# A change to a kernel

A Trainium2 kernel in Tile for eight cores. Each change is traced through the code before it is run; then its result is given, and at the end why.

## The inputs

From the reference program:

~~~python
D_MODEL = 2048
BATCH = 1
SEQ = 512
DEPTH = 1
PLE_DIM = 256
HEAD_DIM = 128
ATTN_HEADS = 8
RET_HEADS = 8
ATTN_WIDTH = ATTN_HEADS * HEAD_DIM
RET_WIDTH = RET_HEADS * HEAD_DIM
MIX_WIDTH = ATTN_WIDTH + RET_WIDTH
IN_COLS = 3 * ATTN_WIDTH + 4 * RET_WIDTH
D_FF = -(-(8 * D_MODEL) // (3 * 256)) * 256
MOBA_BLOCK = 256
MOBA_TOPK = 3
MOBA_Q_CHUNK = 32
RET_CHUNK = 128
ROPE_THETA = 10000.0
RMS_EPS = 1e-6
NEG_INF = -1e30
kernel_name = "hymba_moba_retnet_hybrid_layer"
_drawn_inputs = setup_float32
def setup_float32(seed: int = 0) -> dict:
    key = jax.random.key(0)
    ks = jax.random.split(key, 20)
    f32 = jnp.float32
    nrm = lambda k, shape, fan: jax.random.normal(k, shape, f32) * (fan ** -0.5)
    gain = lambda k, shape: 1.0 + 0.05 * jax.random.normal(k, shape, f32)
    return {
        "x": jax.random.normal(ks[0], (BATCH, SEQ, D_MODEL), f32),
        "p": jax.random.normal(ks[1], (DEPTH, BATCH, SEQ, PLE_DIM), f32),
        "g_mix": gain(ks[2], (DEPTH, D_MODEL)),
        "w_in": nrm(ks[3], (DEPTH, D_MODEL, IN_COLS), D_MODEL),
        "q_norm": gain(ks[4], (DEPTH, HEAD_DIM)),
        "k_norm": gain(ks[5], (DEPTH, HEAD_DIM)),
        "g_ret": gain(ks[6], (DEPTH, RET_WIDTH)),
        "w_o": nrm(ks[7], (DEPTH, MIX_WIDTH, D_MODEL), MIX_WIDTH),
        "g_ffn": gain(ks[8], (DEPTH, D_MODEL)),
        "w_gate": nrm(ks[9], (DEPTH, D_MODEL, D_FF), D_MODEL),
        "w_up": nrm(ks[10], (DEPTH, D_MODEL, D_FF), D_MODEL),
        "w_down": nrm(ks[11], (DEPTH, D_FF, D_MODEL), D_FF),
        "g_ple": gain(ks[12], (DEPTH, D_MODEL)),
        "w_ple_gate": nrm(ks[13], (DEPTH, D_MODEL, D_MODEL), D_MODEL),
        "b_ple_gate": 0.01 * jax.random.normal(ks[14], (DEPTH, D_MODEL), f32),
        "w_ple_proj": nrm(ks[15], (DEPTH, PLE_DIM, D_MODEL), PLE_DIM),
    }
def setup_float32(seed=0):
    import zlib
    import numpy as np
    out = dict(_drawn_inputs(seed))
    spreads = {}
    factors = {'q_norm': 8.0, 'k_norm': 8.0, 'g_ret': 2.746, 'g_ple': 23.881, 'b_ple_gate': 200.0}
    for name, (base, spread) in spreads.items():
        noise = np.random.default_rng([zlib.crc32(name.encode()), seed]).standard_normal(out[name].shape)
        drawn = base * np.exp(spread * noise) if base else spread * noise
        out[name] = __import__('jax').numpy.asarray(drawn.astype(out[name].dtype))
    for name, factor in factors.items():
        out[name] = (out[name] * factor).astype(out[name].dtype)
    return out
def setup_inputs():
    return {k: jnp.asarray(v).astype(jnp.bfloat16) for k, v in setup_float32(0).items()}
~~~

## The kernel

This version passes the check below.

~~~python
import numpy as np
from concourse import bass, mybir
GROUPS = [list(range(8))]
ALL = ("core_a", "core_b", "hbm")
BF = mybir.dt.bfloat16
F32 = mybir.dt.float32
ACT = mybir.ActivationFunctionType
ALU = mybir.AluOpType
AXX = mybir.AxisListType.X
P = 128
NT = 4
EPS = 1e-6
NEG = -1e30
def input_shard_spec():
    return {
        "x": (None, None, ALL),
        "w_in": (None, None, ALL),
        "g_mix": (None, ALL),
        "w_o": (None, None, ALL),
        "w_gate": (None, None, ALL),
        "w_up": (None, None, ALL),
        "w_down": (None, ALL, None),
        "w_ple_gate": (None, None, ALL),
        "w_ple_proj": (None, None, ALL),
        "g_ffn": (None, ALL),
        "g_ple": (None, ALL),
        "b_ple_gate": (None, ALL),
        "g_ret": (None, ALL),
    }
def _rope_tables():
    pos = np.arange(512, dtype=np.float32)
    fa = np.power(np.float32(10000.0), -np.arange(0, 128, 2, dtype=np.float32) / np.float32(128))
    fr = np.power(np.float32(10000.0), -np.linspace(0.0, 1.0, 64, dtype=np.float32))
    out = []
    for f in (fa, fr):
        ang = (pos[:, None] * f[None, :].astype(np.float32)).astype(np.float32)
        out += [np.cos(ang), np.sin(ang)]
    tab = np.stack(out, axis=1).astype(np.float32)
    return np.ascontiguousarray(tab.reshape(NT, P, 4 * 64).transpose(1, 0, 2).reshape(P, -1))
def _consts():
    q = np.arange(P)
    mask = np.where(q[None, :] > q[:, None], np.float32(NEG), np.float32(0.0))
    h = np.arange(8, dtype=np.float32)
    lg = np.log(1.0 - np.power(2.0, -5.0 - h)).astype(np.float32)
    lg = np.broadcast_to(lg, (P, 8)).copy().view(np.uint16).view(mybir.dt.np(BF))
    return np.concatenate([np.concatenate([np.eye(P, dtype=np.float32), mask], axis=1).astype(mybir.dt.np(BF)), lg], axis=1)
def kernel(tc, ins, outs):
    nc = tc.nc
    v, s, pe, sp = nc.vector, nc.scalar, nc.tensor, nc.sync
    out = outs[0][0]
    x = ins["x"][0]
    rope_d = nc.inline_tensor(_rope_tables(), name="rope_tab")
    const_d = nc.inline_tensor(_consts(), name="const_tab")
    from contextlib import ExitStack
    with ExitStack() as es:
        wp = es.enter_context(tc.sbuf_pool(name="weights", bufs=1))
        wsh = es.enter_context(tc.sbuf_pool(name="wshared", bufs=16))
        cp = es.enter_context(tc.sbuf_pool(name="consts", bufs=1))
        w1 = es.enter_context(tc.sbuf_pool(name="work1", bufs=1))
        wk = es.enter_context(tc.sbuf_pool(name="work", bufs=2))
        bg = es.enter_context(tc.sbuf_pool(name="big", bufs=10))
        ps = es.enter_context(tc.psum_pool(name="psum", bufs=8))
        def big(shape, dt=BF):
            return bg.tile(shape, dt, name="big", tag="big")
        def bank(dt=F32):
            return ps.tile([P, 512 if dt == F32 else 1024], dt, name="bank", tag="bank")
        order = [[("x", 0), ("x", 1), ("z", 0), ("z", 1), ("x", 2), ("mix", 0)], [("z", 2), ("x1", 0), ("mix", 1)], [("x1", 1), ("z", 3), ("mix", 2)],
                 [("rs", 0)], [("x1", 2), ("x2", 0), ("mix", 3)], [("rs", 1)], [("x1", 3), ("o", 0), ("x2", 1)], [("rs", 2)],
                 [("o", 1), ("x2", 2)], [("aa", 0), ("aa", 1), ("xh", 0), ("xh", 1), ("st", 3), ("o", 2), ("o", 3)]]
        opened = {}
        def open_next():
            if not order or order[0][0][0] == "rs":
                return
            dsts = [[big([P, 8, {"o": 256, "mix": 256, "aa": 128, "z": 128, "xh": 128, "st": 1}.get(kind, 258)], F32 if kind in ("z", "st") else BF)
                     for _ in range(2 if (kind, t) == ("x", 2) else 1)] for kind, t in order[0]]
            cm = tc.collective(replica_groups=GROUPS, shared_outs=[d_[:] for dst in dsts for d_ in dst], sems=len(dsts))
            cc = cm.__enter__()
            for key, dst, sem in zip(order[0], dsts, cc.sems):
                opened[key] = [cm, cc, dst, sem, 0]
        def send(kind, t, *srcs):
            e = opened[kind, t]
            how = {"rearrange": "R p S f -> S p R f"} if kind in ("aa", "z") else {"repeat": "R p f -> S p R f"}
            e[4] = sum(e[1].remote_dma_broadcast_einops(d_[:], src, remote_sem=e[3], **how) for d_, src in zip(e[2], srcs))
        def recv(kind, t):
            cm, cc, dst, sem, inc = opened.pop((kind, t))
            cc.wait_inc(sem, inc, acquire=[d_[:] for d_ in dst])
            if not opened:
                cm.__exit__(None, None, None)
                order.pop(0)
                open_next()
            return dst if len(dst) > 1 else dst[0]
        def gather(kind, t, src):
            send(kind, t, src)
            return recv(kind, t)
        def reduce_scatter(t, dst, src):
            assert order.pop(0) == [("rs", t)]
            with tc.collective(replica_groups=GROUPS, shared_outs=[dst], shared_ins=[src], sems=1) as cc:
                (recv,) = cc.sems
                inc = cc.remote_dma_broadcast_einops(dst, src, remote_sem=recv, reduce="R p S n -> S p n", op=ALU.add)
                cc.wait_inc(recv, inc, acquire=[dst], acquire_for_writing=[src])
            open_next()
        xown = cp.tile([P, NT, 256], BF, name="xown")
        sp.dma_start(out=xown[:], in_=x.rearrange("(t p) c -> p t c", p=P))
        cst = cp.tile([P, 272], BF, name="cst")
        s.dma_start(out=cst[:], in_=const_d[:, :])
        gv = cp.tile([8, P], BF, name="gv")
        gvm = cp.tile([2, P], BF, name="gvm")
        sp.dma_start(out=gvm[:], in_=ins["g_mix"][0].rearrange("(k p) -> k p", p=P))
        warm_in = cp.tile([P, 1], F32, name="warm_in")
        v.memset(warm_in[:], 0.0)
        s.activation(warm_in[:], warm_in[:], ACT.Square)
        qkg = cp.tile([P, 2, P], BF, name="qkg")
        bple = cp.tile([P, 256], BF, name="bple")
        win = [wsh.tile([P, 7, P], BF, name="wsh", tag="wsh") for k in range(16)]
        wv = ins["w_in"][0].rearrange("(k p) (s c) -> k p s c", p=P, s=7)
        paced, win_dma = [], []
        SYNC = mybir.DependencyInfo(mybir.DependencyClass.Sync, mybir.DependencyReason.DATA)
        def load(dst, src, depth=5):
            i = sp.dma_start(out=dst, in_=src)
            i = getattr(i, "ins", i)
            if len(paced) >= depth:
                tc.add_manual_dep(i, paced[-depth].name, SYNC, reason="pace the bulk loads")
            paced.append(i)
            return i
        for k in range(16):
            win_dma.append(load(win[k][:], wv[k], 3 if k < 6 else 4))
            if k == 10:
                for r, n in enumerate(("g_ffn", "g_ple")):
                    sp.dma_start(out=gv[2 * r : 2 * r + 2, :], in_=ins[n][0].rearrange("(k p) -> k p", p=P))
                sp.dma_start(out=gv[4:5, :], in_=ins["g_ret"][:, :])
        rope = cp.tile([P, NT, 2, 2, 64], F32, name="rope")
        rope2 = rope[:].rearrange("p t a b f -> p (t a b f)")
        apid, vpid = s.partition_id(), v.partition_id()
        asend = {j: ((apid * 7 + j) & 7) * P for j in range(7)}
        vsend = {j: ((vpid * 7 + j) & 7) * P for j in (3, 4, 5, 6, 7)}
        arecv = {i: ((((apid + (i + 1)) >> 3) + i) & 7) * P for i in range(7)}
        vrecv = {i: ((((vpid + (i + 1)) >> 3) + i) & 7) * P for i in range(2)}
        wo = [wp.tile([P, 4, 256], BF, name=f"wo{i}") for i in range(4)]
        wgu = [wp.tile([P, 2, 704], BF, name=f"wgu{k}") for k in range(16)]
        decay = cp.tile([P, NT, P], F32, name="decay")
        def load_mid():
            i = load(rope2[:, 0:256], rope_d[:, 0:256], 4)
            tc.add_manual_dep(i, last_copy[0].name, SYNC, reason="these loads behind the first exchange of heads")
            sp.dma_start(out=qkg[:, 0, :], in_=ins["q_norm"][0].partition_broadcast(P))
            sp.dma_start(out=qkg[:, 1, :], in_=ins["k_norm"][0].partition_broadcast(P))
            wov = ins["w_o"][0].rearrange("(k p) c -> p k c", p=P)
            for i in range(4):
                load(wo[i][:], wov[:, 4 * i : 4 * i + 4, :], 4)
                if i == 1:
                    load(rope2[:, 256:512], rope_d[:, 256:512], 4)
            for a, n in enumerate(("w_gate", "w_up")):
                if a == 1:
                    load(rope2[:, 512:768], rope_d[:, 512:768])
                for k in range(16):
                    load(wgu[k][:, a, :], ins[n][0][k * P : (k + 1) * P, :], 4 + a)
            load(rope2[:, 768:1024], rope_d[:, 768:1024])
        wtl = [wp.tile([P, P], BF, name=f"wtl{k}") for k in range(16)]
        def build_tail(a):
            for k in range(16):
                nc.gpsimd.tensor_copy(wtl[k][:, 64 * a : 64 * a + 64], wgu[k][:, a, 640:704])
        rel = decay
        def build_rel():
            nc.gpsimd.iota(rel[:], [[-P, NT], [1, P]], base=P * (NT - 1), channel_multiplier=-1, allow_small_or_imprecise_dtypes=True)
            nc.gpsimd.affine_select(rel[:, NT - 1, :], rel[:, NT - 1, :], [[1, P]], ALU.is_ge, 1e6, base=0, channel_multiplier=-1)
        def build_decay():
            lg = cp.tile([P, 2], F32, name="lg")
            v.memset(lg[:, 1:2], -0.5 * float(np.log(128.0)))
            s.copy(lg[:, 0:1], cst[:, 256:272].bitcast(F32)[:, bass.ds(apid, 1)])
            s.activation(decay[:].rearrange("p a c -> p (a c)"), rel[:].rearrange("p a c -> p (a c)"), ACT.Exp, bias=lg[:, 1:2], scale=lg[:, 0:1])
        wd = {}
        wd5 = [wp.tile([P, 1024], BF, name=f"wd5_{g}") for g in range(2)]
        for g in range(2):
            nc.gpsimd.memset(wd5[g][64:128, :], 0.0)
        def load_late():
            for g in range(2):
                for k in range(6):
                    n = P if k < 5 else 64
                    w = wd5[g] if k == 5 else wsh.tile([P, 1024], BF, name="wsh", tag="wsh")
                    wd[k, g] = w
                    load(w[0:n, :], ins["w_down"][0][k * P : k * P + n, g * 1024 : (g + 1) * 1024])
            for i in range(4):
                w = wsh.tile([P, 4, 256], BF, name="wsh", tag="wsh")
                wpg.append(w)
                load(w[:], wpv[:, 4 * i : 4 * i + 4, :])
            load(bple[:], ins["b_ple_gate"][0].partition_broadcast(P))
            load(pin[:], ins["p"][0, 0].rearrange("(t p) c -> p t c", p=P))
            load(wpj[:], ins["w_ple_proj"][0].rearrange("(k p) c -> p k c", p=P))
        pin = cp.tile([P, NT, 256], BF, name="pin")
        wpj = wp.tile([P, 2, 256], BF, name="wpj")
        wpg = []
        wpv = ins["w_ple_gate"][0].rearrange("(k p) c -> p k c", p=P)
        idb = cst[:, 0:P]
        msk = cst[:, P : 2 * P]
        mcol = cp.tile([P, 1], BF, name="mcol")
        v.memset(mcol[:], 1.0 / 2048.0)
        onb = cp.tile([P, P], BF, name="onb")
        v.memset(onb[:], 1.0)
        gT = cp.tile([P, 7], F32, name="gT")
        gmix, gffn, gple, gret = gT[:, 0:2], gT[:, 2:4], gT[:, 4:6], gT[:, 6:7]
        def gains(lo, n, src):
            gp = bank(BF)
            pe.transpose(gp[:, 0:n], src[0:n, :], idb[0:n, 0:n])
            v.tensor_copy(gT[:, lo : lo + n], gp[:, 0:n])
        idf = cp.tile([P, P], F32, name="idf")
        ms = cp.tile([P, NT], F32, name="ms")
        rxs = cp.tile([P, NT], F32, name="rxs")
        rx = [rxs[:, i : i + 1] for i in range(NT)]
        hT = {}
        I32 = mybir.dt.int32
        def rsqrt(o, i, between=()):
            other = list(between)
            def gap():
                if other:
                    other.pop(0)()
            n = i.shape[1]
            h = wk.tile([P, 4], F32, name="nwh")
            y = wk.tile([P, 4], F32, name="nwy")
            y2 = wk.tile([P, 4], F32, name="nwz")
            hh, yy, zz = h[:, 0:n], y[:, 0:n], y2[:, 0:n]
            v.tensor_scalar(hh, i, EPS, -0.5, ALU.add, ALU.mult)
            gap()
            v.tensor_scalar(yy.bitcast(I32), hh.bitcast(I32), 1, -1, ALU.logical_shift_right, ALU.bitwise_xor)
            gap()
            v.tensor_scalar(yy.bitcast(I32), yy.bitcast(I32), float(0x9EF759E0), None, ALU.add)
            gap()
            for it in range(2):
                for c in range(n):
                    cc = slice(c, c + 1)
                    v.scalar_tensor_tensor(y2[:, cc], y[:, cc], h[:, cc], y[:, cc], ALU.mult, ALU.mult)
                gap()
                v.scalar_tensor_tensor(o if it == 1 else yy, zz, 1.5, yy, ALU.add, ALU.mult)
                if it == 0:
                    gap()
            while other:
                gap()
        def stage_x(t, after=None):
            pay = w1.tile([P, 258], BF, name=f"pay0_{t}")
            jk = wk.tile([P, 256], BF, name="jk0")
            tp = bank(BF)
            for b in range(2):
                pe.transpose(tp[:, b * P : (b + 1) * P], xown[:, t, b * P : (b + 1) * P], idb)
            if t == 0:
                gains(0, 2, gvm)
            s.activation(jk[:], xown[:, t, :], ACT.Square, scale=2048.0**-0.5, accum_out=ms[:, t : t + 1])
            for b in range(2):
                v.tensor_scalar(pay[:, b * P : (b + 1) * P], tp[:, b * P : (b + 1) * P], gmix[:, b : b + 1], None, ALU.mult)
            e = nc.gpsimd if after is not None else v
            i = e.tensor_copy(pay[:, 256:257], ms[:, t : t + 1])
            if after is not None:
                tc.add_manual_dep(getattr(i, "ins", i), after.name, SYNC, reason="this exchange behind the loads that come first")
            e.tensor_tensor(pay[:, 257:258], ms[:, t : t + 1], pay[:, 256:257], ALU.subtract)
            return pay
        def stat_x(m, t):
            for i in range(2):
                v.tensor_reduce(m[:, i : i + 1], hT[t + i][:, :, 256:258], mybir.AxisListType.XY, ALU.add)
        zall, zpay, last_copy = {}, {}, {}
        def own_slot(pf, start, j):
            at = pf[:, bass.ds(start, P)]
            return bass.AP(tensor=at.tensor, offset=at.offset, ap=[list(d) for d in at.ap], runtime_checks=at.runtime_checks,
                           dep_tracking_offset=pf[:, j * P : (j + 1) * P].offset)
        def stage_a(t):
            za, zb = bank(), bank()
            pay = big([P, 8, P], F32)
            zpay[t] = pay
            pf = pay[:].rearrange("p a b -> p (a b)")
            v.memset(own_slot(pf, vsend[7], 7), 0.0)
            for k in range(16):
                st, sp_ = k == 0, k == 15
                hk = hT[t][:, k // 2, (k % 2) * P : (k % 2 + 1) * P]
                pe.matmul(za[:, 0:512], hk, win[k][:, 0:4, :], start=st, stop=sp_)
                pe.matmul(zb[:, 0:384], hk, win[k][:, 4:7, :], start=st, stop=sp_)
                yield
            for j in (4, 0, 5, 1, 6, 2, 3):
                src = za[:, j * P : (j + 1) * P] if j < 4 else zb[:, (j - 4) * P : (j - 3) * P]
                if t == 0 and j > 2:
                    i = v.tensor_scalar(own_slot(pf, vsend[j], j), src, rx[t], None, ALU.mult)
                    last_copy[0] = getattr(i, "ins", i)
                else:
                    s.activation(own_slot(pf, asend[j], j), src, ACT.Copy, scale=rx[t])
            yield
            if t:
                send("z", t, pay[:])
            zall[t] = recv("z", t)
        qkT = [cp.tile([P, 4, P], BF, name=f"qkT{t}") for t in range(NT)]
        vv = [cp.tile([P, 2, P], BF, name=f"vv{t}") for t in range(NT)]
        mixall = {}
        def stage_b(t):
            z = zall[t][:].rearrange("p a b -> p (a b)")
            n = t + 1
            def sec(i, where=arecv):
                return z[:, bass.ds(where[i], P)]
            m2 = wk.tile([P, 2], F32, name="m2")
            jk = wk.tile([P, 2, P], BF, name="jk")
            za_s = w1.tile([P, 2, P], F32, name="za_s")
            za_r = w1.tile([P, 2, P], F32, name="za_r")
            ma_, mr_ = [w1.tile([P, 2, 2, 64], F32, name=f"mb{kind}") for kind in range(2)]
            zr_s = w1.tile([P, 2, P], F32, name="zr_s")
            for h in range(2):
                s.activation(jk[:, h, :], sec(h), ACT.Square, scale=128.0**-0.5, accum_out=m2[:, h : h + 1])
            s.copy(zr_s[:, 0, :], sec(3))
            s.copy(zr_s[:, 1, :], sec(4))
            s.copy(vv[t][:, 1, :], sec(5))
            s.copy(vv[t][:, 0, :], sec(2))
            zg = wk.tile([P, P], F32, name="zg")
            s.activation(zg[:], sec(6), ACT.Copy, scale=0.5)
            sl = wk.tile([P, P], F32, name="sl")
            s.activation(sl[:], zg[:], ACT.Tanh)
            qk = wk.tile([P, 4, P], BF, name="qk")
            def rope_steps(kind, z_, m_, dst, e):
                z4 = z_[:].rearrange("p h (a f) -> p (h a) f", a=2)
                m4 = m_[:].rearrange("p h a f -> p (h a) f")
                zz = z_[:].rearrange("p h (a f) -> p h a f", a=2)
                dd = dst.rearrange("p h (a f) -> p h a f", a=2)
                cos, sin = [rope[:, t, kind, i, :].unsqueeze(1).to_broadcast([P, 4, 64]) for i in range(2)]
                return [lambda: e.tensor_tensor(m4, z4, sin, ALU.mult), lambda: e.tensor_tensor(z4, z4, cos, ALU.mult),
                        lambda: e.tensor_tensor(dd[:, :, 0, :], zz[:, :, 0, :], m_[:, :, 1, :], ALU.subtract),
                        lambda: e.tensor_tensor(dd[:, :, 1, :], zz[:, :, 1, :], m_[:, :, 0, :], ALU.add)]
            steps = rope_steps(1, zr_s, mr_, qk[:, 2:4, :], nc.gpsimd)
            for step in steps[:3]:
                step()
            yield
            sqk = wk.tile([P, 2], F32, name="sqk")
            for h in range(2):
                v.tensor_tensor(za_s[:, h, :], sec(h, vrecv), qkg[:, h, :], ALU.mult)
            rsqrt(sqk[:], m2[:], rope_steps(0, za_s, ma_, za_r[:], v))
            for h in range(2):
                v.tensor_scalar(qk[:, h, :], za_r[:, h, :], sqk[:, h : h + 1], None, ALU.mult)
            rope_steps(1, zr_s, mr_, qk[:, 2:4, :], v)[3]()
            yield
            tp = bank(BF)
            for h in range(4):
                pe.transpose(tp[:, h * P : (h + 1) * P], qk[:, h, :], idb)
            v.tensor_copy(qkT[t][:].rearrange("p a b -> p (a b)"), tp[:, 0:512])
            yield
            R = bank()
            for j in range(n):
                pe.matmul(R[:, j * P : (j + 1) * P], qkT[j][:, 3, :], qkT[t][:, 2, :], start=True, stop=True)
            S = bank()
            for j in range(n):
                pe.matmul(S[:, j * P : (j + 1) * P], qkT[t][:, 0, :], qkT[j][:, 1, :], start=True, stop=j < t)
            pe.matmul(S[:, t * P : n * P], idb, msk, start=False, stop=True)
            nm = wk.tile([P, 2], F32, name="nm")
            v.tensor_reduce(nm[:, 0:1], S[:, 0 : n * P], AXX, ALU.max, negate=True)
            v.tensor_scalar(nm[:, 1:2], nm[:, 0:1], 128.0**-0.5, None, ALU.mult)
            pf = w1.tile([P, 512], F32, name="pf")
            l = wk.tile([P, 2], F32, name="l")
            s.activation(pf[:, 0 : n * P], S[:, 0 : n * P], ACT.Exp, bias=nm[:, 1:2],
                         scale=128.0**-0.5, accum_out=l[:, 0:1])
            pr = wk.tile([P, 512], BF, name="pr")
            v.tensor_tensor(pr[:, 0 : n * P], R[:, 0 : n * P],
                            decay[:, NT - n :, :].rearrange("p a b -> p (a b)"), ALU.mult)
            yield
            rr = bank()
            for j in range(n):
                pe.matmul(rr[:, 0:P], pr[:, j * P : (j + 1) * P], vv[j][:, 1, :], start=j == 0, stop=j == t)
            mr = wk.tile([P, 4], F32, name="mr")
            s.activation(jk[:, 0, :], rr[:, 0:P], ACT.Square, scale=128.0**-0.5, accum_out=mr[:, 0:1])
            v.reciprocal(l[:, 1:2], l[:, 0:1])
            pb = wk.tile([P, 512], BF, name="pb")
            v.tensor_scalar(pb[:, 0 : n * P], pf[:, 0 : n * P], l[:, 1:2], None, ALU.mult)
            yield
            pt = bank(BF)
            for j in range(n):
                pe.transpose(pt[:, j * P : (j + 1) * P], pb[:, j * P : (j + 1) * P], idb)
            pts = wk.tile([P, 512], BF, name="pts")
            s.copy(pts[:, 0 : n * P], pt[:, 0 : n * P])
            v.scalar_tensor_tensor(sl[:], sl[:], 1.0, zg[:], ALU.add, ALU.mult)
            rm = mr[:, 3:4]
            rsqrt(rm, mr[:, 0:1])
            ro = wk.tile([P, P], BF, name="ro")
            v.scalar_tensor_tensor(ro[:], rr[:, 0:P], rm, sl[:], ALU.mult, ALU.mult)
            yield
            aT = bank()
            for j in range(n):
                pe.matmul(aT[:, 0:P], vv[j][:, 0, :], pts[:, j * P : (j + 1) * P], start=j == 0, stop=j == t)
            rT = bank(BF)
            pe.transpose(rT[:, 0:P], ro[:], idb)
            mix = wk.tile([P, 2, P], BF, name="mix")
            v.tensor_copy(mix[:, 0, :], aT[:, 0:P])
            v.tensor_scalar(mix[:, 1, :], rT[:, 0:P], gret, None, ALU.mult)
            send("mix", t, mix[:].rearrange("p a b -> p (a b)"))
            yield
            mixall[t] = recv("mix", t)
        def stat_rows(t, sq, pay):
            st = bank()
            for b in range(2):
                pe.matmul(st[:, 0:1], sq[:, b, :], mcol[:], start=b == 0, stop=b == 1)
            v.tensor_copy(pay[:, 256:257], st[:, 0:1])
            v.tensor_tensor(pay[:, 257:258], st[:, 0:1], pay[:, 256:257], ALU.subtract)
        def token_scale(recv, name):
            m = wk.tile([P, 2], F32, name=name + "m")
            mh = wk.tile([P, 1], F32, name=name + "h")
            ml = wk.tile([P, 1], F32, name=name + "l")
            mb16 = wk.tile([P, 1], BF, name=name + "b")
            v.tensor_reduce(m[:, 0:1], recv[:, :, 256:258], mybir.AxisListType.XY, ALU.add)
            rsqrt(m[:, 1:2], m[:, 0:1])
            v.tensor_copy(mb16[:], m[:, 1:2])
            v.tensor_copy(mh[:], mb16[:])
            v.tensor_tensor(ml[:], m[:, 1:2], mh[:], ALU.subtract)
            dg = wk.tile([P, 2, P], BF, name=name + "g")
            v.tensor_scalar(dg[:, 0, :], idb, mh[:], None, ALU.mult)
            v.tensor_scalar(dg[:, 1, :], idb, ml[:], None, ALU.mult)
            def spread():
                rb = bank()
                for i in range(2):
                    pe.matmul(rb[:, 0:P], onb[:], dg[:, i, :], start=i == 0, stop=i == 1)
                o = wk.tile([P, P], F32, name=name + "d")
                v.tensor_copy(o[:], rb[:, 0:P])
                return o
            return spread
        x1o, x1all, rb2s, x2o, x2all = {}, {}, {}, {}, {}
        def stage_c(t):
            pay = wk.tile([P, 258], BF, name="pay2")
            sq = wk.tile([P, 2, P], BF, name="sq")
            xo = cp.tile([P, 256], F32, name=f"x1o{t}")
            x1o[t] = xo
            xcs = []
            for b in range(2):
                xc = bank()
                xcs.append(xc)
                cs = slice(b * P, (b + 1) * P)
                pe.matmul(xc[:, 0:P], xown[:, t, cs], idb, start=True, stop=False)
                for h in range(2):
                    for R in range(8):
                        k = h * 8 + R
                        pe.matmul(xc[:, 0:P], wo[k // 4][:, k % 4, cs], mixall[t][:, R, h * P : (h + 1) * P],
                                  start=False, stop=k == 15)
                s.activation(sq[:, b, :], xc[:, 0:P], ACT.Square)
                v.tensor_scalar(pay[:, cs], xc[:, 0:P], gffn[:, b : b + 1], None, ALU.mult)
                yield
            for b in range(2):
                s.copy(xo[:, b * P : (b + 1) * P], xcs[b][:, 0:P])
            yield
            stat_rows(t, sq, pay)
            x1all[t] = gather("x1", t, pay[:])
        hTs = [cp.tile([P, 6, P], BF, name=f"ffh{i}") for i in range(2)]
        for i in range(2):
            nc.gpsimd.memset(hTs[i][64:128, 5, :], 0.0)
        def stage_f(t):
            xa = x1all[t]
            G, Z = bank(), bank()
            def blocks(dst, j, w):
                for k in range(16):
                    pe.matmul(dst[:, j * P : (j + 1) * P], w(k),
                              xa[:, k // 2, (k % 2) * P : (k % 2 + 1) * P], start=k == 0, stop=k == 15)
            for j in range(4):
                blocks(G, j, lambda k: wgu[k][:, 0, j * P : (j + 1) * P])
                if j == 1:
                    spread = token_scale(xa, "rs1")
                if j == 3:
                    rs = spread()
                yield
            blocks(Z, 0, lambda k: wgu[k][:, 0, 512:640])
            rb2 = wk.tile([P, P], F32, name="rb2")
            v.scalar_tensor_tensor(rb2[:], rs[:], 0.5, rs[:], ALU.mult, ALU.mult)
            rb2s[t] = rb2
            h = hTs[t % 2]
            gs = w1.tile([P, 6, P], F32, name="gs")
            gf = gs[:].rearrange("p a b -> p (a b)")
            v.tensor_tensor(gs[:, 0:4, :], G[:].rearrange("p (a b) -> p a b", a=4), rs[:].unsqueeze(1).to_broadcast([P, 4, P]), ALU.mult)
            s.activation(gf[:, 0:512], gf[:, 0:512], ACT.Tanh, scale=0.5)
            yield
            blocks(Z, 1, lambda k: wgu[k][:, 1, 512:640])
            v.scalar_tensor_tensor(gf[:, 0:512], gf[:, 0:512], 1.0, G[:], ALU.add, ALU.mult)
            if t == NT - 1:
                v.tensor_tensor(gs[:, 0:4, :], gs[:, 0:4, :], rb2[:].unsqueeze(1).to_broadcast([P, 4, P]), ALU.mult)
            v.tensor_tensor(gs[:, 4, :], Z[:, 0:P], rs[:], ALU.mult)
            s.activation(gf[:, 512:640], gf[:, 512:640], ACT.Tanh, scale=0.5)
            yield
            for j in range(4):
                U = bank()
                blocks(U, 0, lambda k: wgu[k][:, 1, j * P : (j + 1) * P])
                if j == 0:
                    v.scalar_tensor_tensor(gf[:, 512:640], gf[:, 512:640], 1.0, Z[:, 0:P], ALU.add, ALU.mult)
                    if t == NT - 1:
                        v.tensor_tensor(gs[:, 4, :], gs[:, 4, :], rb2[:], ALU.mult)
                    v.tensor_tensor(h[:, 4, :], gf[:, 512:640], Z[:, P : 2 * P], ALU.mult)
                v.tensor_tensor(h[:, j, :], gf[:, j * P : (j + 1) * P], U[:, 0:P], ALU.mult)
                if j == 2:
                    v.scalar_tensor_tensor(gf[0:64, 640:768], gf[0:64, 640:768], 1.0, Z2[0:64, 0:P], ALU.add, ALU.mult)
                    if t == NT - 1:
                        v.tensor_tensor(gs[0:64, 5, :], gs[0:64, 5, :], rb2[0:64, :], ALU.mult)
                    v.tensor_tensor(h[0:64, 5, :], gf[0:64, 640:768], Z2[64:128, 0:P], ALU.mult)
                yield
                if j == 1:
                    Z2 = bank()
                    blocks(Z2, 0, lambda k: wtl[k][:])
                    v.tensor_tensor(gs[0:64, 5, :], Z2[0:64, 0:P], rs[0:64, :], ALU.mult)
                    s.activation(gf[0:64, 640:768], gf[0:64, 640:768], ACT.Tanh, scale=0.5)
                    yield
            last = t == NT - 1
            pay = [big([P, 8, P]) for g in range(2)] if last else big([P, 2048])
            for g in range(4):
                dns = [bank(), bank()] if last else [bank()] * 2
                for j in range(4):
                    dn = dns[j // 2]
                    c = 8 * (g % 2) + 2 * j + g // 2 if last else g * 4 + j
                    for i, k in enumerate((4, 0, 1, 5, 2, 3)):
                        pe.matmul(dn[:, j * P : (j + 1) * P], wd[k, c // 8][:, (c % 8) * P : (c % 8 + 1) * P], h[:, k, :],
                                  start=i == 0, stop=i == 5)
                if last:
                    dst = pay[g // 2][:, 4 * (g % 2) : 4 * (g % 2) + 4, :].rearrange("p a b -> p (a b)")
                    v.tensor_copy(dst[:, 0:256], dns[0][:, 0:256])
                    s.copy(dst[:, 256:512], dns[1][:, 256:512])
                    if g % 2:
                        rsd[t, g // 2] = gather("aa", g // 2, pay[g // 2][:])
                else:
                    if g % 2:
                        v.tensor_copy(pay[:, g * 512 : (g + 1) * 512], dn[:])
                    else:
                        s.copy(pay[:, g * 512 : (g + 1) * 512], dn[:])
                    if g == 3:
                        r = wk.tile([P, 256], BF, name="rsd")
                        reduce_scatter(t, r[:], pay[:].rearrange("p (s n) -> p s n", s=8))
                        rsd[t] = r
                yield
        rsd = {}
        def stage_d(t):
            x2 = x1o[t]
            tm = wk.tile([P, 256], F32, name="tm")
            v.tensor_tensor(tm[:].rearrange("p (a b) -> p a b", a=2), rsd[t][:].rearrange("p (a b) -> p a b", a=2),
                            rb2s[t][:].unsqueeze(1).to_broadcast([P, 2, P]), ALU.mult)
            v.tensor_tensor(x2[:], x2[:], tm[:], ALU.add)
            x2o[t] = x2
            pay = wk.tile([P, 258], BF, name="pay4")
            sq = wk.tile([P, 2, P], BF, name="sq4")
            s.activation(sq[:].rearrange("p a b -> p (a b)"), x2[:], ACT.Square)
            v.tensor_tensor(pay[:, 0:256].rearrange("p (a b) -> p a b", a=2), x2[:].rearrange("p (a b) -> p a b", a=2),
                            gple.unsqueeze(2).to_broadcast([P, 2, P]), ALU.mult)
            yield
            stat_rows(t, sq, pay)
            x2all[t] = gather("x2", t, pay[:])
        def stage_d_last():
            t = NT - 1
            x2 = x1o[t]
            x2o[t] = x2
            sq = wk.tile([P, 2, P], BF, name="sq4")
            x2all[t] = []
            for b in range(2):
                pay = w1.tile([P, 128], BF, name=f"pay5_{b}")
                cs = slice(b * P, (b + 1) * P)
                acc = bank()
                for R in range(8):
                    pe.matmul(acc[:, 0:P], idb, rsd[t, b][:, R, :], start=R == 0, stop=R == 7)
                v.tensor_tensor(x2[:, cs], x2[:, cs], acc[:, 0:P], ALU.add)
                s.activation(sq[:, b, :], x2[:, cs], ACT.Square)
                v.tensor_scalar(pay[:, 0:P], x2[:, cs], gple[:, b : b + 1], None, ALU.mult)
                send("xh", b, pay[:])
                yield
                if b == 1:
                    st = bank()
                    for i in range(2):
                        pe.matmul(st[:, 0:1], sq[:, i, :], mcol[:], start=i == 0, stop=i == 1)
                    ms3 = w1.tile([P, 1], F32, name="ms3")
                    v.tensor_copy(ms3[:], st[:, 0:1])
                    send("st", t, ms3[:])
                x2all[t].append(recv("xh", b))
                yield
        def warm(n, src):
            w = bank()
            for _ in range(n):
                pe.matmul(w[:], idb, src, start=True, stop=True)
        proj = cp.tile([P, NT, 256], F32, name="proj")
        def stage_p(t):
            tp = bank(BF)
            for b in range(2):
                pe.transpose(tp[:, b * P : (b + 1) * P], pin[:, t, b * P : (b + 1) * P], idb)
            pT = wk.tile([P, 2, P], BF, name="pT")
            v.tensor_copy(pT[:].rearrange("p a b -> p (a b)"), tp[:, 0:256])
            yield
            pj = bank()
            for k in range(2):
                pe.matmul(pj[:, 0:256], pT[:, k, :], wpj[:, k, :], start=k == 0, stop=k == 1)
            v.tensor_scalar(proj[:, t, :], pj[:, 0:256], 0.5, None, ALU.mult)
        def stage_e(t):
            xa = x2all[t]
            m = wk.tile([P, 2], F32, name="me")
            v.tensor_reduce(m[:, 0:1], xa[:, :, 256:258], mybir.AxisListType.XY, ALU.add)
            rsqrt(m[:, 1:2], m[:, 0:1])
            yield
            xt = bank()
            for b in range(2):
                pe.transpose(xt[:, b * P : (b + 1) * P], x2o[t][:, b * P : (b + 1) * P], idf[:])
            pg = bank()
            for k in range(16):
                pe.matmul(pg[:, 0:256], xa[:, k // 2, (k % 2) * P : (k % 2 + 1) * P], wpg[k // 4][:, k % 4, :],
                          start=k == 0, stop=k == 15)
                if t == 2 and k == 9:
                    yield
            yield
            pre = wk.tile([P, 256], F32, name="pre")
            v.scalar_tensor_tensor(pre[:], pg[:, 0:256], m[:, 1:2], bple[:], ALU.mult, ALU.add)
            s.activation(pre[:], pre[:], ACT.Tanh, scale=0.5)
            v.scalar_tensor_tensor(pre[:], pre[:], 1.0, proj[:, t, :], ALU.add, ALU.mult)
            po = wk.tile([P, 256], BF, name="po")
            v.tensor_tensor(po[:], pre[:], xt[:, 0:256], ALU.add)
            oa = gather("o", t, po[:])
            if t < 2:
                store(t, oa)
            else:
                late[t] = oa
        late = {}
        def store(t, oa):
            return sp.dma_start(out=out[t * P : (t + 1) * P, :], in_=oa[:].rearrange("p r f -> p (r f)"))
        def stage_e_last():
            t = NT - 1
            xt = bank()
            for b in range(2):
                pe.transpose(xt[:, b * P : (b + 1) * P], x2o[t][:, b * P : (b + 1) * P], idf[:])
            xs = wk.tile([P, 256], F32, name="xs")
            s.copy(xs[:], xt[:, 0:256])
            pg = [bank(), bank()]
            pre = wk.tile([P, 256], F32, name="pre")
            po = wk.tile([P, 256], BF, name="po")
            m = wk.tile([P, 2], F32, name="me")
            yield
            def gate(b, c):
                for R in range(8):
                    k = 2 * R + b
                    pe.matmul(pg[c][:, 0:P], x2all[t][b][:, R, 0:P], wpg[k // 4][:, k % 4, c * P : (c + 1) * P],
                              start=b == 0 and R == 0, stop=b == 1 and R == 7)
            gate(0, 0)
            gate(0, 1)
            yield
            gate(1, 0)
            gate(1, 1)
            v.tensor_reduce(m[:, 0:1], recv("st", t)[:], mybir.AxisListType.XY, ALU.add)
            rsqrt(m[:, 1:2], m[:, 0:1])
            for c in range(2):
                cs = slice(c * P, (c + 1) * P)
                v.scalar_tensor_tensor(pre[:, cs], pg[c][:, 0:P], m[:, 1:2], bple[:, cs], ALU.mult, ALU.add)
                s.activation(pre[:, cs], pre[:, cs], ACT.Tanh, scale=0.5)
            for c in range(2):
                cs = slice(c * P, (c + 1) * P)
                v.scalar_tensor_tensor(pre[:, cs], pre[:, cs], 1.0, proj[:, t, cs], ALU.add, ALU.mult)
            for c in range(2):
                cs = slice(c * P, (c + 1) * P)
                i = v.tensor_tensor(po[:, cs], pre[:, cs], xs[:, cs], ALU.add)
            oa = gather("o", t, po[:])
            j = store(2, late[2])
            tc.add_manual_dep(getattr(j, "ins", j), getattr(i, "ins", i).name, SYNC, reason="this store behind the last exchange")
            store(t, oa)
        def run(g, n=1):
            for _ in range(n):
                next(g, None)
        with tc.manual_schedule(engines={mybir.EngineType.PE, mybir.EngineType.DVE, mybir.EngineType.Activation, mybir.EngineType.Pool, mybir.EngineType.SP}):
            c = [stage_c(t) for t in range(NT)]
            d = [stage_d(t) for t in range(NT)]
            e = [stage_e(t) for t in range(NT)]
            f = [stage_f(t) for t in range(NT)]
            open_next()
            b = [stage_b(t) for t in range(NT)]
            d[NT - 1] = stage_d_last()
            pays = {0: stage_x(0)}
            send("x", 0, pays[0][:])
            pays[1] = stage_x(1)
            send("x", 1, pays[1][:])
            hT[0], hT[1] = recv("x", 0), recv("x", 1)
            pays[2], pays[3] = stage_x(2, win_dma[11]), stage_x(3, win_dma[11])
            send("x", 2, pays[2][:], pays[3][:])
            warm(6, xown[:, 0:2, :])
            build_rel()
            v.tensor_copy(idf[:], idb)
            mx = wk.tile([P, 2], F32, name="mx")
            stat_x(mx, 0)
            rsqrt(rxs[:, 0:2], mx[:])
            build_decay()
            a = [stage_a(t) for t in range(NT)]
            run(a[0], 4)
            for n in (2, 2, 2, 3, 3):
                run(a[0], n)
                run(a[1])
            run(a[0])
            load_mid()
            send("z", 0, zpay[0][:])
            hT[2], hT[3] = recv("x", 2)
            mx2 = wk.tile([P, 2], F32, name="mx")
            stat_x(mx2, 2)
            rsqrt(rxs[:, 2:4], mx2[:])
            run(a[0])
            run(a[1], 3)
            gains(2, 5, gv)
            run(a[1], 8)
            run(b[0], 2)
            run(a[1])
            run(a[2], 5)
            run(b[0])
            run(a[1])
            run(a[2], 1)
            run(b[0])
            run(a[2], 2)
            run(b[0])
            run(a[2], 2)
            run(b[0])
            run(a[2], 3)
            run(b[0])
            run(b[1], 2)
            run(a[2], 3)
            run(b[0])
            run(a[2])
            run(a[3], 3)
            run(c[0], 3)
            run(a[3])
            run(c[0])
            run(b[1])
            run(a[2])
            run(a[3], 2)
            run(b[1])
            run(a[3], 3)
            run(b[1])
            run(a[3], 1)
            run(b[1])
            run(a[3], 1)
            load_late()
            p_ = [stage_p(t) for t in range(NT)]
            def weave(g, plan):
                for i in range(15):
                    run(g)
                    for x_ in plan.get(i, ()):
                        x_() if callable(x_) else run(x_)
            B1, B2, B3 = b[1], b[2], b[3]
            C1, C2, C3 = c[1], c[2], c[3]
            D0, D1, D2, D3 = d
            E0, E1, E2, E3 = e
            A3 = a[3]
            weave(f[0], {0: [B1, A3, A3, A3], 1: [A3, A3, A3, B1, B2, B2], 2: [lambda: build_tail(0), C1, C1, C1], 3: [C1], 4: [A3, lambda: build_tail(1), B2],
                         6: [B2], 9: [B2], 11: [B2], 13: [B2, B2]})
            weave(f[1], {0: [B3], 1: [B3], 3: [C2, C2, C2], 4: [C2, B3], 6: [B3], 8: [p_[0]], 9: [B3], 10: [p_[0]], 11: [B3], 12: [D0], 13: [D0, B3, B3]})
            weave(f[2], {0: [E0], 1: [E0], 2: [E0], 3: [C3, C3, C3], 4: [C3], 7: [p_[1]], 8: [p_[1]],
                         11: [D1, p_[2]], 12: [D1, p_[2]], 13: [p_[3]], 14: [p_[3]]})
            weave(f[3], {0: [E1], 1: [E1], 2: [E1], 4: [D2], 6: [D2], 12: [E2]})
            E3 = stage_e_last()
            run(D3)
            run(E2)
            run(D3)
            run(D3)
            run(E2)
            run(D3)
            run(E3)
            run(E3)
            run(E2)
            run(D3)
            run(E3)
~~~

## The check

Each version is built for the chip and then run in the instruction-level simulator with its race detector on. The run must end, and the outputs must be finite and agree with the reference within bounds. A version can fail by a data race, a semaphore race, a deadlock, NaN or inf, wrong values, a read of memory that it has not written, or a refusal by the build. The simulator fills memory that was never written with NaN and refuses most reads of bytes that still belong to an earlier tile. Tile gives a tile its slot at its first write; tiles of one tag take their slots in the order in which the code first writes them, while other ready work may be reordered; a deadlock over slots is found when the kernel is built.

## Change 1, to the kernel above

~~~diff
--- before.py
+++ after.py
@@ -71,7 +71,7 @@
         def open_next():
             if not order or order[0][0][0] == "rs":
                 return
-            dsts = [[big([P, 8, {"o": 256, "mix": 256, "aa": 128, "z": 128, "xh": 128, "st": 1}.get(kind, 258)], F32 if kind in ("z", "st") else BF)
+            dsts = [[big([P, 8, {"o": 256, "mix": 256, "aa": 128, "z": 128, "xh": 128, "st": 1}.get(kind, 129)], BF if kind in ("o", "mix", "aa", "xh") else F32)
                      for _ in range(2 if (kind, t) == ("x", 2) else 1)] for kind, t in order[0]]
             cm = tc.collective(replica_groups=GROUPS, shared_outs=[d_[:] for dst in dsts for d_ in dst], sems=len(dsts))
             cc = cm.__enter__()
@@ -100,7 +100,9 @@
                 cc.wait_inc(recv, inc, acquire=[dst], acquire_for_writing=[src])
             open_next()
         xown = cp.tile([P, NT, 256], BF, name="xown")
-        sp.dma_start(out=xown[:], in_=x.rearrange("(t p) c -> p t c", p=P))
+        xv = x.rearrange("(t p) c -> p t c", p=P)
+        sp.dma_start(out=xown[:, 0, :], in_=xv[:, 0, :])
+        sp.dma_start(out=xown[:, 1:4, :], in_=xv[:, 1:4, :])
         cst = cp.tile([P, 272], BF, name="cst")
         s.dma_start(out=cst[:], in_=const_d[:, :])
         gv = cp.tile([8, P], BF, name="gv")
@@ -234,25 +236,26 @@
             while other:
                 gap()
         def stage_x(t, after=None):
-            pay = w1.tile([P, 258], BF, name=f"pay0_{t}")
+            pay32 = w1.tile([P, 129], F32, name=f"pay0_{t}")
+            pay = pay32[:].bitcast(BF)
             jk = wk.tile([P, 256], BF, name="jk0")
             tp = bank(BF)
             for b in range(2):
                 pe.transpose(tp[:, b * P : (b + 1) * P], xown[:, t, b * P : (b + 1) * P], idb)
             if t == 0:
                 gains(0, 2, gvm)
-            s.activation(jk[:], xown[:, t, :], ACT.Square, scale=2048.0**-0.5, accum_out=ms[:, t : t + 1])
+            stat = pay32[:, 128:129]
+            own = stat if after is None else ms[:, t : t + 1]
+            s.activation(jk[:], xown[:, t, :], ACT.Square, scale=2048.0**-0.5, accum_out=own)
             for b in range(2):
                 v.tensor_scalar(pay[:, b * P : (b + 1) * P], tp[:, b * P : (b + 1) * P], gmix[:, b : b + 1], None, ALU.mult)
-            e = nc.gpsimd if after is not None else v
-            i = e.tensor_copy(pay[:, 256:257], ms[:, t : t + 1])
             if after is not None:
+                i = nc.gpsimd.tensor_copy(stat, own)
                 tc.add_manual_dep(getattr(i, "ins", i), after.name, SYNC, reason="this exchange behind the loads that come first")
-            e.tensor_tensor(pay[:, 257:258], ms[:, t : t + 1], pay[:, 256:257], ALU.subtract)
-            return pay
+            return pay32
         def stat_x(m, t):
             for i in range(2):
-                v.tensor_reduce(m[:, i : i + 1], hT[t + i][:, :, 256:258], mybir.AxisListType.XY, ALU.add)
+                v.tensor_reduce(m[:, i : i + 1], hT[t + i][:, :, 256:258].bitcast(F32), mybir.AxisListType.XY, ALU.add)
         zall, zpay, last_copy = {}, {}, {}
         def own_slot(pf, start, j):
             at = pf[:, bass.ds(start, P)]
@@ -381,18 +384,17 @@
             send("mix", t, mix[:].rearrange("p a b -> p (a b)"))
             yield
             mixall[t] = recv("mix", t)
-        def stat_rows(t, sq, pay):
+        def stat_rows(t, sq, pay32):
             st = bank()
             for b in range(2):
                 pe.matmul(st[:, 0:1], sq[:, b, :], mcol[:], start=b == 0, stop=b == 1)
-            v.tensor_copy(pay[:, 256:257], st[:, 0:1])
-            v.tensor_tensor(pay[:, 257:258], st[:, 0:1], pay[:, 256:257], ALU.subtract)
+            v.tensor_copy(pay32[:, 128:129], st[:, 0:1])
         def token_scale(recv, name):
             m = wk.tile([P, 2], F32, name=name + "m")
             mh = wk.tile([P, 1], F32, name=name + "h")
             ml = wk.tile([P, 1], F32, name=name + "l")
             mb16 = wk.tile([P, 1], BF, name=name + "b")
-            v.tensor_reduce(m[:, 0:1], recv[:, :, 256:258], mybir.AxisListType.XY, ALU.add)
+            v.tensor_reduce(m[:, 0:1], recv[:, :, 256:258].bitcast(F32), mybir.AxisListType.XY, ALU.add)
             rsqrt(m[:, 1:2], m[:, 0:1])
             v.tensor_copy(mb16[:], m[:, 1:2])
             v.tensor_copy(mh[:], mb16[:])
@@ -410,7 +412,8 @@
             return spread
         x1o, x1all, rb2s, x2o, x2all = {}, {}, {}, {}, {}
         def stage_c(t):
-            pay = wk.tile([P, 258], BF, name="pay2")
+            pay32 = wk.tile([P, 129], F32, name="pay2")
+            pay = pay32[:].bitcast(BF)
             sq = wk.tile([P, 2, P], BF, name="sq")
             xo = cp.tile([P, 256], F32, name=f"x1o{t}")
             x1o[t] = xo
@@ -431,8 +434,8 @@
             for b in range(2):
                 s.copy(xo[:, b * P : (b + 1) * P], xcs[b][:, 0:P])
             yield
-            stat_rows(t, sq, pay)
-            x1all[t] = gather("x1", t, pay[:])
+            stat_rows(t, sq, pay32)
+            x1all[t] = gather("x1", t, pay32[:])[:].bitcast(BF)
         hTs = [cp.tile([P, 6, P], BF, name=f"ffh{i}") for i in range(2)]
         for i in range(2):
             nc.gpsimd.memset(hTs[i][64:128, 5, :], 0.0)
@@ -522,14 +525,15 @@
                             rb2s[t][:].unsqueeze(1).to_broadcast([P, 2, P]), ALU.mult)
             v.tensor_tensor(x2[:], x2[:], tm[:], ALU.add)
             x2o[t] = x2
-            pay = wk.tile([P, 258], BF, name="pay4")
+            pay32 = wk.tile([P, 129], F32, name="pay4")
+            pay = pay32[:].bitcast(BF)
             sq = wk.tile([P, 2, P], BF, name="sq4")
             s.activation(sq[:].rearrange("p a b -> p (a b)"), x2[:], ACT.Square)
             v.tensor_tensor(pay[:, 0:256].rearrange("p (a b) -> p a b", a=2), x2[:].rearrange("p (a b) -> p a b", a=2),
                             gple.unsqueeze(2).to_broadcast([P, 2, P]), ALU.mult)
             yield
-            stat_rows(t, sq, pay)
-            x2all[t] = gather("x2", t, pay[:])
+            stat_rows(t, sq, pay32)
+            x2all[t] = gather("x2", t, pay32[:])[:].bitcast(BF)
         def stage_d_last():
             t = NT - 1
             x2 = x1o[t]
@@ -575,7 +579,7 @@
         def stage_e(t):
             xa = x2all[t]
             m = wk.tile([P, 2], F32, name="me")
-            v.tensor_reduce(m[:, 0:1], xa[:, :, 256:258], mybir.AxisListType.XY, ALU.add)
+            v.tensor_reduce(m[:, 0:1], xa[:, :, 256:258].bitcast(F32), mybir.AxisListType.XY, ALU.add)
             rsqrt(m[:, 1:2], m[:, 0:1])
             yield
             xt = bank()
@@ -655,7 +659,7 @@
             send("x", 0, pays[0][:])
             pays[1] = stage_x(1)
             send("x", 1, pays[1][:])
-            hT[0], hT[1] = recv("x", 0), recv("x", 1)
+            hT[0], hT[1] = recv("x", 0)[:].bitcast(BF), recv("x", 1)[:].bitcast(BF)
             pays[2], pays[3] = stage_x(2, win_dma[11]), stage_x(3, win_dma[11])
             send("x", 2, pays[2][:], pays[3][:])
             warm(6, xown[:, 0:2, :])
@@ -666,24 +670,25 @@
             rsqrt(rxs[:, 0:2], mx[:])
             build_decay()
             a = [stage_a(t) for t in range(NT)]
-            run(a[0], 4)
-            for n in (2, 2, 2, 3, 3):
+            run(a[0], 5)
+            run(a[1], 2)
+            for n in (2, 2, 2, 2, 3):
                 run(a[0], n)
                 run(a[1])
             run(a[0])
             load_mid()
             send("z", 0, zpay[0][:])
-            hT[2], hT[3] = recv("x", 2)
+            hT[2], hT[3] = [d_[:].bitcast(BF) for d_ in recv("x", 2)]
             mx2 = wk.tile([P, 2], F32, name="mx")
             stat_x(mx2, 2)
             rsqrt(rxs[:, 2:4], mx2[:])
             run(a[0])
             run(a[1], 3)
             gains(2, 5, gv)
-            run(a[1], 8)
+            run(a[1], 6)
             run(b[0], 2)
             run(a[1])
-            run(a[2], 5)
+            run(a[2], 7)
             run(b[0])
             run(a[1])
             run(a[2], 1)
@@ -695,10 +700,10 @@
             run(a[2], 3)
             run(b[0])
             run(b[1], 2)
-            run(a[2], 3)
+            run(a[2], 1)
             run(b[0])
             run(a[2])
-            run(a[3], 3)
+            run(a[3], 5)
             run(c[0], 3)
             run(a[3])
             run(c[0])
@@ -723,11 +728,12 @@
             D0, D1, D2, D3 = d
             E0, E1, E2, E3 = e
             A3 = a[3]
-            weave(f[0], {0: [B1, A3, A3, A3], 1: [A3, A3, A3, B1, B2, B2], 2: [lambda: build_tail(0), C1, C1, C1], 3: [C1], 4: [A3, lambda: build_tail(1), B2],
-                         6: [B2], 9: [B2], 11: [B2], 13: [B2, B2]})
-            weave(f[1], {0: [B3], 1: [B3], 3: [C2, C2, C2], 4: [C2, B3], 6: [B3], 8: [p_[0]], 9: [B3], 10: [p_[0]], 11: [B3], 12: [D0], 13: [D0, B3, B3]})
-            weave(f[2], {0: [E0], 1: [E0], 2: [E0], 3: [C3, C3, C3], 4: [C3], 7: [p_[1]], 8: [p_[1]],
-                         11: [D1, p_[2]], 12: [D1, p_[2]], 13: [p_[3]], 14: [p_[3]]})
+            F1 = f[1]
+            weave(f[0], {0: [B1, A3, A3], 1: [A3, A3, B1, B2, B2], 2: [lambda: build_tail(0), C1, C1, C1], 3: [C1], 4: [A3, lambda: build_tail(1), B2],
+                         6: [B2], 10: [B2], 11: [B2], 12: [B3, F1], 13: [B2, B2, F1]})
+            weave(f[1], {0: [B3], 1: [C2, C2, C2], 2: [C2, B3], 4: [B3], 5: [D0], 7: [D0], 8: [B3], 9: [B3, p_[0]], 10: [p_[0]], 11: [B3, B3]})
+            weave(f[2], {0: [E0], 1: [E0], 2: [E0], 3: [C3, C3, C3], 4: [C3], 6: [p_[1]], 7: [D1], 8: [p_[1]], 9: [D1],
+                         11: [p_[2]], 12: [p_[2]], 13: [p_[3]], 14: [p_[3]]})
             weave(f[3], {0: [E1], 1: [E1], 2: [E1], 4: [D2], 6: [D2], 12: [E2]})
             E3 = stage_e_last()
             run(D3)
~~~

### Trace

1. Hunks in order.
 - `open_next`: kinds x, x1 and x2 become F32 `[P, 8, 129]`; tag "big" is unchanged.
 - `xown` load: split into two SP DMAs, tile row 0 and rows 1:4.
 - `stage_x`: `pay0_t` becomes F32 `[P, 129]`, viewed as BF `[P, 258]`. The statistic is one F32 at column 128.
 - `stat_x`, `stat_rows`, `token_scale`, `stage_e`: the statistic is F32.
 - `stage_c`, `stage_d`: "pay2" and "pay4" take the same form; `gather` results are bitcast to BF.
 - `recv("x", …)`: results are bitcast to BF.
 - Run counts of a[0] to a[3] shift.
 - Weaves: B3 and two steps of f[1] move into f[0]; C2, D0, D1, `p_` move.

2. Sizes. x kinds: 8·129·4 = 4128 bytes, the old 8·258·2 = 4128. `z` and `st` are named in the dict and stay F32 because only o, mix, aa and xh are BF. `pay0_t`: 516 bytes both ways. No SBUF growth.

3. Does the exchange agree on shape? `send("x", 0, pays[0][:])` passes F32 `[P, 129]`, since `return pay32` returns the tile; the destination is F32 `[P, 8, 129]`. `stage_c` and `stage_d` gather `pay32[:]`. `xh` still sends BF `[P, 128]` into BF 128. There is no cast in any of them, so the bytes move unchanged.

4. Views. `[P, 8, 129]` F32 becomes `[P, 8, 258]` BF. `hk = hT[t][:, k // 2, (k % 2) * P : …]` reads BF columns 0..255 of row k//2, as before. `[:, :, 256:258].bitcast(F32)` is step 258 → 129, count 2 → 1, byte offset 512, aligned to 4. A width-changing bitcast of a slice already exists in `cst[:, 256:272].bitcast(F32)`. The reduce over `[P, 8, 1]` with XY has the shape that `recv("st", t)` already uses.

5. Who writes the statistic? For t = 0, 1 `own = stat`, so `accum_out` on ScalarE writes `pay32[:, 128:129]`, F32 in SBUF. For t = 2, 3 it writes `ms[:, t]` and `nc.gpsimd.tensor_copy(stat, own)` moves it, SBUF to SBUF, legal for GpSimd. `ms[:, 0:2]` is no longer written; its only readers were in `stage_x`, and now only columns 2 and 3 are read. `stat_rows` copies PSUM `st` to `pay32[:, 128:129]` on VectorE. Columns 0:256 come from the two `tensor_scalar` calls (or the one `tensor_tensor` in `stage_d`). All 516 bytes are written before each send. Is the sum the same? Formerly hi + lo BF parts were added; now one F32, at least as exact.

6. Does `i` exist at `add_manual_dep`? It is set on the line above, inside the same `if`. Closed.

7. The `xown` split: rows 0 and 1:4 cover NT = 4, and `warm(6, xown[:, 0:2, :])` reads both parts, whose waits Tile derives from the two writes. Partition dim stays first on both sides.

8. Counts for `stage_a`: 16 matmul yields, run 17 copies, run 18 receives.
 - a[0]: 5 + (2+2+2+2+3) = 16, then 17, `send`, 18.
 - a[1]: 2 + 5 + 3 + 6 = 16, then 17, 18.
 - a[2]: 7+1+2+2+3+1 = 16, then 17, 18.
 - a[3]: 5+1+2+3+1+1 = 13; f[0] trip 0 gives 15, trip 1 gives 17, trip 4 gives 18.
 `hT[2]` is assigned before a[2] starts. `send("z", 0, …)` still follows run 17 of a[0].

9. `stage_f` has 15 steps: G j=0..3 (0–3), 4, 5, U0 6, U1 7, Z2 8, U2 9, U3 10, g=0..3 (11–14), with `reduce_scatter` at 14. F1 runs steps 0 and 1 inside f[0], so trip i of f[1]'s weave is step i+2: rs 1 comes at trip 12, and trips 13 and 14 find nothing left. Plan keys end at 11.
 `xa = x1all[1]` is needed at F1's first step, f[0] trip 12. C1 runs three times at trip 2 and once at trip 3; `stage_c` has three yields, so the fourth run gathers x1 1 at trip 3. Closed.

10. Does `assert order.pop(0) == [("rs", t)]` hold? `stage_b` takes 8 runs, mix sent in run 7 and received in run 8.
 - Before rs 0 (f[0] trip 14): B1 has 6 early runs plus trips 0 and 1 = 8, closing z 2, x1 0, mix 1. Group x1 1 (trip 3), z 3 (trip 4), mix 2: B2 runs 2 at trip 1, then trips 4, 6, 10, 11, and 2 at trip 13 = 8. It closes at 13, where `open_next` meets "rs" and returns.
 - Before rs 1 (f[1] trip 12): C2 three at 1, one at 2, so x1 2; D0 at 5 and 7, so x2 0; B3 at f[0] 12, then 0, 2, 4, 8, 9, and two at 11 = 8, so mix 3. Closed at 11.
 - Before rs 2 (f[2] trip 14): E0 sends o 0 at trip 2, C3 x1 3 at 4, D1 x2 1 at 9. Closed.
 No send finds its key missing: x1 2 and x2 0 are opened after rs 0.

11. Sources of the moved reads. B3 at f[0] trip 12 reads `zall[3]`, set at trip 4, and rope rows loaded in `load_mid`. C2 at trip 1 reads `mixall[2]` from trip 13 of f[0]. D0 at 5 reads `rsd[0]` from rs 0; D1 at f[2] trip 7 reads `rsd[1]` from rs 1. E0 reads `proj[0]`, finished at f[1] trip 10; `proj[1]` ends at f[2] trip 8 before E1.

12. Slots with one buffer. B3's first run writes `zr_s` and `mr_` while B2 still has two runs. B2 last used them in run 2, at trip 1. `pf`: B2 reads it in run 5 (trip 10), B3 writes it at f[1] trip 4. `gs`: f[1] first writes it at step 4, its trip 2, after f[0] ended. Two-buffer tags of `stage_b`: in the weaves only B2 and B3 overlap, B1 ended at trip 1. `rb2`: f[2] writes the slot of f[0] at its step 4, D0 having read at f[1] trip 5. f[3] takes f[1]'s at its step 4, after D1 at f[2] trip 7.

13. PSUM, 8 banks. At the start: a[0] and a[1] hold 4, with short-lived banks besides. From f[0] trip 12: G of f[1] is held through its step 5, plus one `dn`, plus `aT` and `rT` of B2: 4. At f[1] trip 1: G, two `xc`, one `rb`; at trip 2 Z, `st` and `tp` join as the `xc` pair is freed, at most about 6. Every release lies before the next need in written order, so no circular wait.

14. "big", 10 slots. Group 1 takes 7, with the pays of a[0] and a[1] 9. After rs 0: x1 1, mix 2, z 3, the three new tiles and f[0]'s pay, 7. When x1 1, z 3 and mix 2 open: with z 2, x1 0, mix 1, a[3]'s pay and hT 3, 8. "wsh": `load_late` places 14 tiles behind `win`; a[3] now has 3 matmul runs left rather than 5, and PE does not wait for those loads to finish a[3].

15. Weighing. No fault was found. The riskiest new access is f[1]'s early read of `x1all[1]` with its bank G held across f[0]'s tail, closed by C1's fourth run at trip 3 and the count of 4 banks. Next is the F32/BF view of the payload, closed by equal byte layout in step 4. What remains uncertain is the builder's handling of a bitcast on a strided three-dimensional slice, which the printed lines support by likeness only. The forecast is a pass.

Verdict before the run: it passes the check (chance of passing: 88 in 100).

### Result

The version passed the check.

## Why change 1 passed

A near version produced NaN or inf:

~~~text
concourse.bass_interp.WorkerFailure: Worker process crashed during simulation: 1 (exit code 1), 5 (exit code 1), 6 (exit code 1), 8 (exit code 1)
Worker 1 raised bass_rust.NonfiniteError: pay0_0_244 has 1 nan elements, 0.0030281007751937986%
(The other workers' errors are in this exception's `raised`, and on stderr.)
~~~

From that version to this one (the hunks that bear on the fault; 7 others are left out):

~~~diff
--- before.py
+++ after.py
@@ -72,5 +72,5 @@
             if not order or order[0][0][0] == "rs":
                 return
-            dsts = [[big([P, 8, {"o": 256, "mix": 256, "aa": 128, "z": 128, "xh": 128, "st": 1}.get(kind, 258)], F32 if kind in ("z", "st") else BF)
+            dsts = [[big([P, 8, {"o": 256, "mix": 256, "aa": 128, "z": 128, "xh": 128, "st": 1}.get(kind, 129)], BF if kind in ("o", "mix", "aa", "xh") else F32)
                      for _ in range(2 if (kind, t) == ("x", 2) else 1)] for kind, t in order[0]]
             cm = tc.collective(replica_groups=GROUPS, shared_outs=[d_[:] for dst in dsts for d_ in dst], sems=len(dsts))
@@ -237,5 +237,6 @@
                 gap()
         def stage_x(t, after=None):
-            pay = w1.tile([P, 258], BF, name=f"pay0_{t}")
+            pay32 = w1.tile([P, 129], F32, name=f"pay0_{t}")
+            pay = pay32[:].bitcast(BF)
             jk = wk.tile([P, 256], BF, name="jk0")
             tp = bank(BF)
@@ -244,5 +245,5 @@
             if t == 0:
                 gains(0, 2, gvm)
-            stat = pay[:, 256:258].bitcast(F32)
+            stat = pay32[:, 128:129]
             own = stat if after is None else ms[:, t : t + 1]
             s.activation(jk[:], xown[:, t, :], ACT.Square, scale=2048.0**-0.5, accum_out=own)
@@ -252,5 +253,5 @@
                 i = nc.gpsimd.tensor_copy(stat, own)
                 tc.add_manual_dep(getattr(i, "ins", i), after.name, SYNC, reason="this exchange behind the loads that come first")
-            return pay
+            return pay32
         def stat_x(m, t):
             for i in range(2):
~~~

The most fragile place is the payload that mixes two formats: 256 BF values and one F32 statistic in 516 bytes per partition. The change keeps it right with `pay32 = w1.tile([P, 129], F32, name=f"pay0_{t}")` and the F32 destinations in `dsts`.

Read as F32, columns 0 to 127 are pairs of BF values. The half that carries an F32's sign and exponent is itself a whole finite BF value, so each pair is finite. Column 128 is the true statistic. The receivers read BF only in columns 0:256, and the reduce reads `256:258` through `.bitcast(F32)`.

The near version declared the same bytes `[P, 258]`, BF, and wrote the statistic through `stat = pay[:, 256:258].bitcast(F32)`. The low 16 bits of an F32 are arbitrary mantissa bits; taken as BF, they can have an all-ones exponent. The message fits: `pay0_0_244` has 1 NaN, 0.0030281%, which is 1 of 128·258 = 33024 elements.

So the deciding rule, from the message's element count, is that the finiteness test took this tile's elements as BF, the dtype it was declared and sent in, not as the F32 through which the statistic was written. The two runs do not separate the declared dtype from the dtype of the access that reads the tile. Likely it fired where the send reads the payload; the message names only the tile. The near version's readers would take the same finite bits, so a chip would probably compute correctly (not run).

The trace in hindsight. The forecast was right. Steps 3 and 4 carried it: equal shapes at both ends, equal bytes, and consumers that read BF only in columns 0..255 and the statistic as F32. They did not ask whether every element is finite under the dtype of the view through which it is read, which is what separated the near version. Step 15 ranked the early read of `x1all[1]` first, which the near run does not bear on.

Recounted: 4128 bytes per receive tile, 16 matmul runs for a[0], a[1] and a[2], 13 for a[3] before the weave, 8 runs for B1, B2 and B3.

The result settles step 15's doubt about a bitcast of the strided slice. That doubt rested on likeness to another bitcast.

To carry over. When one tile carries both bf16 data and an F32 value through bitcasts, check that the bytes each instruction or DMA reads are finite under the dtype of the view it reads them through; F32 over bf16 pairs is safe if the bf16 values are finite, while bf16 over an F32's low half is not.
